# A change to a kernel

A Trainium2 kernel in Tile for eight cores. Each change is traced through the code before it is run; then its result is given, and at the end why.

## The inputs

From the reference program:

~~~python
D_MODEL = 1024
BATCH = 1
SEQ = 2048
DEPTH = 1
N_MIXERS = 2
MEM_LEN = 256
GDN_HEADS = 8
GDN_HEAD_DIM = D_MODEL // GDN_HEADS
GDN_WIDTH = GDN_HEADS * GDN_HEAD_DIM
CONV_WIDTH = 4
CHUNK = 64
DIFF_HEADS = 8
DIFF_HEAD_DIM = D_MODEL // (2 * DIFF_HEADS)
DIFF_WIDTH = 2 * DIFF_HEADS * DIFF_HEAD_DIM
Q_BLOCK = 128
MEM_HEADS = 4
MEM_HEAD_DIM = 128
MEM_WIDTH = MEM_HEADS * MEM_HEAD_DIM
D_FF = 4 * D_MODEL
ALPHA = (2.0 * DEPTH) ** 0.25
BETA_INIT = (8.0 * DEPTH) ** -0.25
LN_EPS = 1e-5
RMS_EPS = 1e-6
GDN_IN = 4 * GDN_WIDTH + 2 * GDN_HEADS + MEM_WIDTH
DIFF_IN = 3 * DIFF_WIDTH + MEM_WIDTH
GDN_CAT = GDN_WIDTH + MEM_WIDTH
DIFF_CAT = DIFF_WIDTH + MEM_WIDTH
kernel_name = 'hybrid_gdn_diffattn_memxattn_deepnorm'
_drawn_inputs = setup_float32
def setup_float32(seed: int = 0) -> dict:
    key = jax.random.key(0)
    ks = iter(jax.random.split(key, 40))
    nrm = lambda shape, s: jax.random.normal(next(ks), shape, jnp.float32) * s
    gain = lambda n: 1.0 + nrm((n,), 0.02)
    bias = lambda n: nrm((n,), 0.02)
    d = D_MODEL
    inp = {}
    inp['x'] = nrm((BATCH, SEQ, d), 1.0)
    inp['mem'] = nrm((BATCH, MEM_LEN, d), 1.0)
    inp['mem_ln_g'] = gain(d)
    inp['mem_ln_b'] = bias(d)
    inp['w_mem_kv'] = nrm((d, 2 * MEM_WIDTH), d ** -0.5)
    inp['l0_w_in'] = nrm((d, GDN_IN), d ** -0.5)
    inp['l0_conv_w'] = nrm((CONV_WIDTH, 3 * GDN_WIDTH), CONV_WIDTH ** -0.5)
    inp['l0_a_log'] = jnp.log(jax.random.uniform(next(ks), (GDN_HEADS,), jnp.float32, 1.0, 16.0))
    dt = jnp.exp(jax.random.uniform(next(ks), (GDN_HEADS,), jnp.float32, math.log(1e-3), math.log(1e-1)))
    inp['l0_dt_bias'] = dt + jnp.log(-jnp.expm1(-dt))
    inp['l0_gate_norm_w'] = gain(GDN_HEAD_DIM)
    inp['l0_w_out'] = nrm((GDN_CAT, d), GDN_CAT ** -0.5 * BETA_INIT)
    inp['l0_ln1_g'] = gain(d)
    inp['l0_ln1_b'] = bias(d)
    inp['l0_w_ff1'] = nrm((d, D_FF), d ** -0.5)
    inp['l0_w_ff2'] = nrm((D_FF, d), D_FF ** -0.5 * BETA_INIT)
    inp['l0_ln2_g'] = gain(d)
    inp['l0_ln2_b'] = bias(d)
    inp['l1_w_in'] = nrm((d, DIFF_IN), d ** -0.5)
    inp['l1_lambda_q1'] = nrm((DIFF_HEAD_DIM,), 0.1)
    inp['l1_lambda_k1'] = nrm((DIFF_HEAD_DIM,), 0.1)
    inp['l1_lambda_q2'] = nrm((DIFF_HEAD_DIM,), 0.1)
    inp['l1_lambda_k2'] = nrm((DIFF_HEAD_DIM,), 0.1)
    inp['l1_subln_w'] = gain(2 * DIFF_HEAD_DIM)
    inp['l1_w_out'] = nrm((DIFF_CAT, d), DIFF_CAT ** -0.5 * BETA_INIT)
    inp['l1_ln1_g'] = gain(d)
    inp['l1_ln1_b'] = bias(d)
    inp['l1_w_ff1'] = nrm((d, D_FF), d ** -0.5)
    inp['l1_w_ff2'] = nrm((D_FF, d), D_FF ** -0.5 * BETA_INIT)
    inp['l1_ln2_g'] = gain(d)
    inp['l1_ln2_b'] = bias(d)
    return inp
def setup_float32(seed=0):
    import zlib
    import numpy as np
    out = dict(_drawn_inputs(seed))
    spreads = {}
    factors = {'mem_ln_g': 8.0,
     'mem_ln_b': 29.39,
     'l0_gate_norm_w': 26.736,
     'l0_ln1_g': 2.709,
     'l0_ln1_b': 2.8,
     'l0_ln2_g': 8.084,
     'l0_ln2_b': 8.148}
    for name, (base, spread) in spreads.items():
        noise = np.random.default_rng([zlib.crc32(name.encode()), seed]).standard_normal(out[name].shape)
        drawn = base * np.exp(spread * noise) if base else spread * noise
        out[name] = __import__('jax').numpy.asarray(drawn.astype(out[name].dtype))
    for name, factor in factors.items():
        out[name] = (out[name] * factor).astype(out[name].dtype)
    return out
def setup_inputs():
    return {k: jnp.asarray(v).astype(jnp.bfloat16) for k, v in setup_float32(0).items()}
~~~

## The kernel

This version passes the check below.

~~~python
import numpy as np
import concourse.bass as bass
import concourse.tile as tile
from concourse import mybir
from concourse.replica_groups import get_cc_xor_peer_info
from concourse.kernels.custom_comms.mesh import (
    tile_mesh_allgather_device,
    tile_mesh_alltoall_device,
)
F32 = mybir.dt.float32
BF = mybir.dt.bfloat16
ALU = mybir.AluOpType
ACTF = mybir.ActivationFunctionType
AX = mybir.AxisListType
ALPHA = 2.0 ** 0.25
GROUPS = [list(range(8))]
def input_shard_spec():
    return {}
def _consts():
    p = np.arange(128)
    c64 = np.arange(64)
    loc = p % 64
    blk = p // 64
    c = {}
    c["ident"] = np.eye(128)
    c["gt"] = ((p[:, None] > p[None, :]) & (blk[:, None] == blk[None, :])) * 1.0
    c["le"] = ((p[:, None] <= p[None, :]) & (blk[:, None] == blk[None, :])) * 1.0
    c["blk0"] = np.repeat((blk == 0)[:, None], 128, 1) * 1.0
    c["blk1"] = np.repeat((blk == 1)[:, None], 128, 1) * 1.0
    c["le64"] = (loc[:, None] <= c64[None, :]) * 1.0
    c["lt64n"] = (loc[:, None] < c64[None, :]) * -1.0
    c["eye64"] = (loc[:, None] == c64[None, :]) * 1.0
    for s in (1, 2, 4, 8, 16, 32):
        same = (loc[:, None] // (2 * s)) == (c64[None, :] // (2 * s))
        m = same & ((loc[:, None] % (2 * s)) < s) & ((c64[None, :] % (2 * s)) >= s)
        c["lev%d" % s] = m * 1.0
    return c
MASK_CONSTS = ["gt", "le", "blk0", "blk1"]
BF_CONSTS = ["le64", "lt64n", "ident", "eye64", "lev1", "lev2", "lev4", "lev8", "lev16", "lev32"]
def kernel(tc, ins, outs):
    nc = tc.nc
    V, S, P, T, SP = nc.vector, nc.scalar, nc.gpsimd, nc.tensor, nc.sync
    x = ins["x"][0]
    out = outs[0][0]
    w_in = ins["l0_w_in"].rearrange("(k p) n -> p k n", p=128)
    pid = SP.partition_id()
    from contextlib import ExitStack
    with ExitStack() as es:
        cp = es.enter_context(tc.tile_pool(name="cp", bufs=1))
        sp = es.enter_context(tc.tile_pool(name="sp", bufs=1))
        mp = es.enter_context(tc.tile_pool(name="mp", bufs=1))
        pp = es.enter_context(tc.tile_pool(name="pp", bufs=1, space=bass.MemoryType.PSUM))
        KB = 1024
        def mt_(off, shape, dt, name):
            return mp.tile(shape, dt, offset=int(off * KB), name=name)
        slots = {}
        def region(base, items):
            o = base
            for nm, kb, n in items:
                slots[nm] = [o, kb, n, 0]
                o += kb * n
            return o
        def rot(nm, shape, dt):
            s = slots[nm]
            off = s[0] + s[1] * (s[3] % s[2])
            s[3] += 1
            return mt_(off, shape, dt, nm)
        region(56, [("r0", 4, 1), ("hT", 8, 1), ("x10", 2, 1), ("x1T0", 2, 1), ("yo0", 1, 2)])
        slots["pr"] = [56, 1, 4, 0]
        region(56, [("mem", 4, 1), ("mlT", 4, 1), ("mkv", 4, 1), ("mv", 2, 1), ("mq", 2, 1), ("mine", 0.5, 1)])
        assert region(74, [("xt", 2, 4), ("xT", 8, 2), ("xoT", 2, 2), ("mg", 2, 1), ("mb", 2, 1)]) <= 106
        assert region(106, [("e", 2, 2), ("t1", 1, 2), ("acc", 2, 1), ("wA", 8, 1), ("wmq", 8, 1), ("wkv", 2, 1), ("pre", 1.03125, 6)]) <= 138.25
        GB = 138.25
        gend = region(GB, [
            ("kT", 1, 2), ("qT", 1, 1), ("vT", 1, 1),
            ("gle", 1, 1), ("D", 0.5, 1), ("DnS", 0.5, 2), ("DI", 0.5, 2), ("egr", 1, 2),
            ("kd", 1, 1), ("nkg", 1, 1), ("qd", 1, 1),
            ("nL", 0.5, 1), ("AT", 0.5, 1), ("Cs", 0.5, 6), ("TT", 0.5, 2), ("TM", 0.5, 2), ("Y", 0.5, 2),
            ("zg", 1, 4), ("sqq", 1, 2), ("t2", 1, 3),
            ("kdB", 2, 2), ("AB", 1, 2), ("MT", 2, 2), ("QT", 1, 2), ("vt", 1, 2),
        ])
        region(GB + 32, [("r1", 4, 1), ("x11", 2, 1), ("x1T1", 2, 1), ("yo1", 1, 2)])
        for h in range(2):
            slots["rel%d" % h] = [slots["yo%d" % h][0], 1, 2, 0]
        def psum(tag, bufs, cols=512, dt=F32):
            return pp.tile([128, cols], dt, tag=tag, bufs=bufs, name="ps_" + tag)
        mm_state = {"next": 0, "fix": None}
        def mmps(cols=512, dt=F32):
            b = mm_state["fix"]
            if b is None:
                b = mm_state["next"]
                mm_state["next"] = 1 - b
            return psum("mm%d" % b, 1, cols, dt)
        def on_bank(b, f, *a):
            mm_state["fix"] = b
            f(*a)
            mm_state["fix"] = None
        def fps(cols=512, dt=F32):
            return psum("f", 2, cols, dt)
        def lps(cols=512, dt=F32):
            return psum("l", 2, cols, dt)
        SB = psum("S", 1)
        def tiny(nm, q, n):
            return (psum("o", 1, n) if nm == "p4o" else fps(n))[:]
        cn = _consts()
        import ml_dtypes
        arr = np.concatenate([cn[k] for k in MASK_CONSTS], 1).astype(ml_dtypes.bfloat16)
        tmask = nc.inline_tensor(np.ascontiguousarray(arr), name="cmask")
        cmask = cp.tile([128, arr.shape[1]], BF, name="cmask")
        arrb = np.concatenate([cn[k] for k in BF_CONSTS], 1).astype(ml_dtypes.bfloat16)
        tb = nc.inline_tensor(np.ascontiguousarray(arrb), name="cbf")
        cbf = cp.tile([128, arrb.shape[1]], BF, name="cbf")
        C = {}
        o = 0
        for k in MASK_CONSTS:
            C[k] = cmask[:, o : o + cn[k].shape[1]]
            o += cn[k].shape[1]
        o = 0
        for k in BF_CONSTS:
            C[k] = cbf[:, o : o + cn[k].shape[1]]
            o += cn[k].shape[1]
        SP.dma_start(out=cbf[:], in_=tb[:, :])
        ident = C["ident"]
        xts = {}
        def load_x(q):
            for t in range(4):
                xx = rot("xt", [128, 1024], BF)
                i = q * 4 + t
                (SP if q or t % 2 == 0 else S).dma_start(out=xx[:], in_=x[i * 128 : (i + 1) * 128, :])
                xts[i] = xx
        load_x(0)
        wA = rot("wA", [128, 8, 512], BF)
        def load_wA(j):
            SP.dma_start(out=wA[:, :, j * 128 : (j + 1) * 128], in_=w_in[:, :, bass.ds(pid * 128 + j * 1024, 128)])
        gw = cp.tile([128, 1], BF, name="gw")
        S.dma_start(out=gw[:], in_=ins["l0_gate_norm_w"].rearrange("(p o) -> p o", o=1))
        load_wA(1)
        cw = cp.tile([128, 3, 4], BF, name="cw")
        for j in range(3):
            SP.dma_start(
                out=cw[:, j, :],
                in_=ins["l0_conv_w"][:, bass.ds(pid * 128 + j * 1024, 128)].rearrange("t c -> c t"),
            )
        wab = cp.tile([128, 8, 2], BF, name="wab")
        for j in range(2):
            SP.dma_start(out=wab[:, :, j : j + 1], in_=w_in[:, :, bass.ds(pid + 4096 + 8 * j, 1)])
        sc2 = cp.tile([128, 2], BF, name="sc2")
        SP.dma_start(out=sc2[:, 0:1], in_=ins["l0_a_log"][bass.ds(pid, 1)].partition_broadcast(128))
        SP.dma_start(out=sc2[:, 1:2], in_=ins["l0_dt_bias"][bass.ds(pid, 1)].partition_broadcast(128))
        SP.dma_start(out=cmask[:], in_=tmask[:, :])
        load_wA(0)
        load_wA(2)
        load_wA(3)
        S.preload_act_table_set("exp_and_others")
        ones_b = cp.tile([128, 128], BF, name="ones_b")
        V.memset(ones_b[:], 1.0)
        warm = psum("o", 1, 128)
        for _ in range(24):
            T.matmul(warm[:], lhsT=ones_b[:], rhs=ones_b[:], start=True, stop=True)
        hp = cp.tile([128, 4], F32, name="hp")
        V.memset(hp[:], 0.5)
        hm = cp.tile([128, 4], F32, name="hm")
        V.memset(hm[:], -0.5)
        def after(inst, earlier):
            tc.add_manual_dep(
                inst.ins,
                earlier.ins.name,
                mybir.DependencyInfo(mybir.DependencyClass.NoSync, mybir.DependencyReason.DATA),
                reason="order",
            )
        cwf = cp.tile([128, 12], F32, name="cwf")
        dg = cp.tile([128, 8, 128], BF, name="dg")
        nea = cp.tile([128, 1], F32, name="nea")
        dtb = cp.tile([128, 1], F32, name="dtb")
        hgw = cp.tile([128, 1], F32, name="hgw")
        def setup(prev):
            first = V.tensor_copy(cwf[:], cw[:].rearrange("p a b -> p (a b)"))
            after(first, prev)
            for j in (4, 5, 6, 7, 0, 1, 2, 3):
                (V if j // 4 == 1 else P).tensor_scalar(dg[:, j, :], ident, cwf[:, j : j + 1], None, ALU.mult)
            S.activation(nea[:], sc2[:, 0:1], ACTF.Exp)
            V.tensor_scalar(nea[:], nea[:], -1.0, None, ALU.mult)
            V.tensor_copy(dtb[:], sc2[:, 1:2])
            after(V.tensor_scalar(hgw[:], gw[:], 0.5, None, ALU.mult), prev)
        eye4 = C["eye64"].unsqueeze(1).broadcast_to([128, 4, 64])
        kdBs = [rot("kdB", [128, 4, 2, 128], BF) for _ in range(2)]
        ABs = [rot("AB", [128, 4, 2, 64], BF) for _ in range(2)]
        for i in range(2):
            P.memset(kdBs[i][:], 0.0)
            P.memset(ABs[i][:], 0.0)
        def fl(t):
            return t[:].rearrange("p a b -> p (a b)")
        def silu2(dst, ps):
            e = rot("e", [128, 512], F32)
            S.activation(e[:], ps[:], ACTF.Tanh, scale=0.5)
            V.scalar_tensor_tensor(dst, e[:], 1.0, ps[:], ALU.add, ALU.mult)
        pre = {}
        zgs = {}
        zparts = {}
        z_fill = {}
        abs_ = {}
        xg = {}
        def gather_x():
            own = own_xT(1)
            every = mt_(24, [128, 8, 1024], BF, "xg")
            tile_mesh_allgather_device(tc, every[:], own[:].rearrange("p k c -> p (k c)"), "R p f -> S p R f", replica_groups=GROUPS)
            xg["v"] = every[:].rearrange("p r (k c) -> p r k c", k=8)
        def own_xT(h):
            ps = mmps(1024, BF)
            pv = ps[:].rearrange("p (k c) -> p k c", k=8)
            for k in range(8):
                T.transpose(pv[:, k, :], M["xo"][h][:, k * 128 : (k + 1) * 128], ident)
            M["xoT", h] = rot("xoT", [128, 8, 128], BF)
            S.copy(M["xoT", h][:], pv)
            return M["xoT", h]
        def front(q):
            if q < 2:
                xT = rot("xT", [128, 8, 512], BF)
                def cols_of(k):
                    return xT[:, k, :]
                def tok_of(t, k):
                    return xT[:, k, t * 128 : (t + 1) * 128]
            else:
                def cols_of(k):
                    return xg["v"][:, 4 * (q - 2) : 4 * (q - 2) + 4, k, :]
                def tok_of(t, k):
                    return xg["v"][:, 4 * (q - 2) + t, k, :]
            for t in range(4 if q < 2 else 0):
                ps = mmps(1024, BF)
                pv = ps[:].rearrange("p (k c) -> p k c", k=8)
                for k in range(8):
                    T.transpose(pv[:, k, :], xts[q * 4 + t][:, k * 128 : (k + 1) * 128], ident)
                dst = xT[:, :, t * 128 : (t + 1) * 128]
                if t == 2 and q or q == 0 and t % 2:
                    vcopy = V.tensor_copy(dst, pv)
                else:
                    S.copy(dst, pv)
            if q == 0:
                setup(vcopy)
            pab = tiny("ab", q, 8).rearrange("p (t c) -> p t c", c=2)
            for t in range(4):
                for k in range(8):
                    T.matmul(pab[:, t, :], lhsT=tok_of(t, k), rhs=wab[:, k, :], start=(k == 0), stop=(k == 7))
            ab = sp.tile([128, 4, 2], F32, tag="ab", bufs=2, name="ab")
            V.tensor_copy(ab[:], pab)
            abs_[q] = ab
            def pj_steps(j, ps):
                dst = ps[:] if q < 2 else ps[:].rearrange("p (r c) -> p r c", r=4)
                for k in range(8):
                    yield T.matmul(dst, lhsT=wA[:, k, j * 128 : (j + 1) * 128], rhs=cols_of(k), start=(k == 0), stop=(k == 7))
            def pj(j):
                ps = mmps()
                for _ in pj_steps(j, ps):
                    pass
                return ps
            def z_steps(b):
                ps = psum("mm%d" % b, 1)
                yield from pj_steps(3, ps)
                zgs[q] = rot("zg", [128, 512], BF)
                silu2(zgs[q][:], ps)
            z_fill[q] = z_steps
            def zpart():
                ps = pj(3)
                zgs[q] = rot("zg", [128, 512], BF)
                silu2(zgs[q][:], ps)
            zparts[q] = zpart
            for j in (1, 0, 2):
                ps = pj(j)
                if True:
                    pt = rot("pre", [128, 515], BF)
                    if q == 0:
                        V.memset(pt[:, 0:3], 0.0)
                    else:
                        P.tensor_copy(pt[:, 0:3], pre[q - 1, j][:, 512:515])
                    S.copy(pt[:, 3:], ps[:])
                    pre[q, j] = pt
        def gates(q):
            ab = abs_[q]
            def small(nm, bufs=1):
                return sp.tile([128, 4], F32, tag=nm, bufs=bufs, name=nm)
            y = small("gy")
            V.tensor_scalar(y[:], ab[:, :, 0], dtb[:], None, ALU.add)
            na = small("gna")
            V.tensor_scalar(na[:], y[:], -1.0, None, ALU.mult)
            V.tensor_tensor(na[:], na[:], y[:], ALU.min)
            u = small("ge")
            S.activation(u[:], na[:], ACTF.Exp)
            p1 = small("gp1")
            V.tensor_scalar(p1[:], u[:], 1.0, None, ALU.add)
            l = small("gl")
            V.tensor_tensor(l[:], u[:], u[:], ALU.mult)
            V.scalar_tensor_tensor(l[:], l[:], -0.3068528, u[:], ALU.mult, ALU.add)
            for _ in range(2):
                E = small("gE")
                S.activation(E[:], l[:], ACTF.Exp, scale=-1.0)
                V.tensor_tensor(E[:], E[:], p1[:], ALU.mult)
                V.scalar_tensor_tensor(l[:], l[:], -1.0, E[:], ALU.add, ALU.add)
            V.scalar_tensor_tensor(l[:], y[:], 0.0, l[:], ALU.max, ALU.add)
            g = small("gg", 2)
            V.tensor_scalar(g[:], l[:], nea[:], None, ALU.mult)
            beta = small("beta", 2)
            S.activation(beta[:], ab[:, :, 1], ACTF.Tanh, scale=0.5)
            V.tensor_scalar(beta[:], beta[:], 0.125, 0.125, ALU.mult, ALU.add)
            ghl = sp.tile([128, 2, 4], BF, tag="ghl", bufs=2, name="ghl")
            V.tensor_copy(ghl[:, 0, :], g[:])
            V.tensor_tensor(ghl[:, 1, :], g[:], ghl[:, 0, :], ALU.subtract)
            pc = tiny("pc", q, 16)
            for i, nm in enumerate(["le", "gt", "blk0", "blk1"]):
                for u in range(2):
                    T.matmul(pc[:, i * 4 : (i + 1) * 4], lhsT=C[nm], rhs=ghl[:, u, :], start=(u == 0), stop=(u == 1))
            ec = sp.tile([128, 4, 4], F32, tag="ec", bufs=3, name="ec")
            S.activation(fl(ec), pc, ACTF.Exp)
            gl = rot("gle", [128, 2, 256], BF)
            P.tensor_tensor(
                gl[:].rearrange("p u (t c) -> p (u t) c", c=64),
                C["le64"].unsqueeze(1).broadcast_to([128, 8, 64]),
                ghl[:].rearrange("p u t -> p (u t)").unsqueeze(2).broadcast_to([128, 8, 64]),
                ALU.mult,
            )
            pd = fps(256)
            for u in range(2):
                T.matmul(pd[:], lhsT=C["gt"], rhs=gl[:, u, :], start=(u == 0), stop=(u == 1))
            D = rot("D", [128, 4, 64], BF)
            S.activation(fl(D), pd[:], ACTF.Exp)
            DnM = rot("DnS", [128, 4, 64], BF)
            DI = rot("DI", [128, 4, 64], BF)
            P.tensor_tensor(DnM[:], D[:], C["lt64n"].unsqueeze(1).broadcast_to([128, 4, 64]), ALU.mult)
            P.tensor_tensor(DI[:], D[:], C["le64"].unsqueeze(1).broadcast_to([128, 4, 64]), ALU.mult)
            nkg = small("nkgc", 2)
            V.tensor_scalar(nkg[:], ec[:, 0, :], -1.0, None, ALU.mult)
            def mk_egr():
                egr = rot("egr", [128, 4, 2, 64], BF)
                pr = fps()
                for a in range(2):
                    for u in range(2):
                        T.matmul(pr[:, a * 256 : a * 256 + 256], lhsT=C["blk%d" % a], rhs=gl[:, u, :], start=(u == 0), stop=(u == 1))
                S.activation(egr[:].rearrange("p t a b -> p a t b"), pr[:].rearrange("p (a t b) -> p a t b", a=2, b=64), ACTF.Exp)
                return egr
            return dict(ec=ec, mk_egr=mk_egr, DnM=DnM, DI=DI, nkg=nkg, beta=beta)
        GA = {}
        def gA(q):
            def conv_silu(j):
                a = rot("qT kT vT".split()[j], [128, 512], BF)
                if j == 2:
                    acc = rot("acc", [128, 512], F32)
                    V.tensor_scalar(acc[:], pre[q, j][:, 3:515], cwf[:, 11:12], None, ALU.mult)
                    for w in range(3):
                        V.scalar_tensor_tensor(acc[:], pre[q, j][:, w : w + 512], cwf[:, 8 + w : 9 + w], acc[:], ALU.mult, ALU.add)
                    silu2(a[:], acc)
                    return a
                ps = fps()
                for w in range(4):
                    T.matmul(ps[:], lhsT=dg[:, j * 4 + w, :], rhs=pre[q, j][:, w : w + 512], start=(w == 0), stop=(w == 3))
                silu2(a[:], ps)
                return a
            kT = conv_silu(1)
            G = gates(q)
            pK = fps(256)
            for t in range(4):
                for a in range(2):
                    cs = slice(t * 128 + a * 64, t * 128 + a * 64 + 64)
                    T.matmul(pK[a * 64 : a * 64 + 64, t * 64 : t * 64 + 64], lhsT=kT[:, cs], rhs=kT[:, cs], start=True, stop=True)
            sq = rot("t1", [128, 512], BF)
            V.tensor_tensor(sq[:], kT[:], kT[:], ALU.mult)
            p4 = tiny("p4k", q, 4)
            for t in range(4):
                T.matmul(p4[:, t : t + 1], lhsT=sq[:, t * 128 : (t + 1) * 128], rhs=ones_b[:, 0:1], start=True, stop=True)
            vsc = sp.tile([128, 4], F32, tag="vsc", bufs=2, name="vsc")
            V.tensor_scalar(vsc[:], p4, 0.25, 1e-6, ALU.mult, ALU.add)
            bet = sp.tile([128, 4], F32, tag="bet", bufs=2, name="bet")
            V.reciprocal(bet[:], vsc[:])
            V.tensor_tensor(bet[:], bet[:], G["beta"][:], ALU.mult)
            P.tensor_tensor(vsc[:], vsc[:], hp[:], ALU.pow)
            bkd = sp.tile([128, 4], F32, tag="bkdc", bufs=2, name="bkdc")
            V.tensor_tensor(bkd[:], G["ec"][:, 1, :], bet[:], ALU.mult)
            betb = bet[:].unsqueeze(2).broadcast_to([128, 4, 64])
            V.tensor_tensor(G["DnM"][:], G["DnM"][:], betb, ALU.mult)
            P.tensor_tensor(G["DI"][:], G["DI"][:], betb, ALU.mult)
            nL = rot("nL", [128, 4, 64], BF)
            V.tensor_tensor(nL[:], pK[:].rearrange("p (a b) -> p a b", b=64), G["DnM"][:], ALU.mult)
            qT = conv_silu(0)
            sqq = rot("sqq", [128, 512], BF)
            S.activation(sqq[:], qT[:], ACTF.Square, scale=0.128)
            pQ = fps(256)
            for t in range(4):
                for a in range(2):
                    cs = slice(t * 128 + a * 64, t * 128 + a * 64 + 64)
                    T.matmul(pQ[a * 64 : a * 64 + 64, t * 64 : t * 64 + 64], lhsT=kT[:, cs], rhs=qT[:, cs], start=True, stop=True)
            AT = rot("AT", [128, 4, 64], BF)
            V.tensor_tensor(AT[:], pQ[:].rearrange("p (a b) -> p a b", b=64), G["DI"][:], ALU.mult)
            pk = fps(512, BF)
            for t in range(4):
                T.transpose(pk[:, t * 128 : (t + 1) * 128], kT[:, t * 128 : (t + 1) * 128], ident)
            kd = rot("kd", [128, 4, 128], BF)
            nkg = rot("nkg", [128, 4, 128], BF)
            pk3 = pk[:].rearrange("p (a b) -> p a b", a=4)
            V.tensor_tensor(kd[:], pk3, bkd[:].unsqueeze(2).broadcast_to([128, 4, 128]), ALU.mult)
            V.tensor_tensor(nkg[:], pk3, G["nkg"][:].unsqueeze(2).broadcast_to([128, 4, 128]), ALU.mult)
            vT = conv_silu(2)
            pv = fps(512, BF)
            for t in range(4):
                T.transpose(pv[:, t * 128 : (t + 1) * 128], vT[:, t * 128 : (t + 1) * 128], ident)
            vt = rot("vt", [128, 4, 128], BF)
            V.tensor_tensor(vt[:], pv[:].rearrange("p (a b) -> p a b", a=4), vsc[:].unsqueeze(2).broadcast_to([128, 4, 128]), ALU.mult)
            egr = G["mk_egr"]()
            qd = rot("qd", [128, 512], BF)
            P.tensor_tensor(qd[:], qT[:], egr[:].rearrange("p a b c -> p (a b c)"), ALU.mult)
            GA[q] = dict(G=G, vt=vt, sqq=sqq, nL=nL, AT=AT, kd=kd, nkg=nkg, qd=qd)
        def gL(q, filler=(), n1=2, n2=2):
            filler = iter(filler)
            def fill(n, prev):
                for u in range(n):
                    i = next(filler, None)
                    if i is None:
                        return
                    if u == 0:
                        after(i, prev)
            A = GA[q]
            nL, AT, kd, nkg, qd = A["nL"], A["AT"], A["kd"], A["nkg"], A["qd"]
            Cs = {}
            for s in (1, 2, 4, 8, 16, 32):
                Cs[s] = rot("Cs", [128, 4, 64], BF)
                (V if s < 4 else P).tensor_tensor(Cs[s][:], nL[:], C["lev%d" % s].unsqueeze(1).broadcast_to([128, 4, 64]), ALU.mult)
            def mm64(ps, L, R):
                for t in range(4):
                    for a in range(2):
                        r = slice(a * 64, a * 64 + 64)
                        last = T.matmul(ps[r, t * 64 : t * 64 + 64], lhsT=L[r, t, :], rhs=R(r, t), start=True, stop=True)
                return last
            TT = rot("TT", [128, 4, 64], BF)
            V.tensor_tensor(TT[:], Cs[1][:], eye4, ALU.add)
            pX = lps(256)
            mm64(pX, TT, lambda r, t: C["eye64"][r, :])
            TM = rot("TM", [128, 4, 64], BF)
            S.copy(fl(TM), pX[:])
            for s in (2, 4, 8, 16, 32):
                pX = lps(256)
                cT = TM
                last = mm64(pX, Cs[s], lambda r, t: cT[r, t, :])
                fill(n1, last)
                Y = rot("Y", [128, 4, 64], BF)
                V.tensor_tensor(Y[:], pX[:].rearrange("p (a b) -> p a b", b=64), eye4, ALU.add)
                pT = lps(256)
                last = mm64(pT, TT, lambda r, t: Y[r, t, :])
                TM2 = rot("TM", [128, 4, 64], BF)
                S.copy(fl(TM2), pT[:])
                if s < 32:
                    pT2 = lps(256)
                    cTT = TT
                    last = mm64(pT2, Y, lambda r, t: cTT[r, t, :])
                    TT = rot("TT", [128, 4, 64], BF)
                    V.tensor_copy(fl(TT), pT2[:])
                fill(n2, last)
                TM = TM2
            for _ in filler:
                pass
            kdB, AB = kdBs[q % 2], ABs[q % 2]
            pf = lps()
            for t in range(4):
                for a in range(2):
                    r = slice(a * 64, a * 64 + 64)
                    T.matmul(pf[r, t * 128 : t * 128 + 128], lhsT=TM[r, t, :], rhs=kd[r, t, :], start=True, stop=True)
            pf3 = pf[:].rearrange("p (a b) -> p a b", a=4)
            S.copy(kdB[0:64, :, 0, :], pf3[0:64])
            V.tensor_copy(kdB[64:128, :, 1, :], pf3[64:128])
            pf = lps(256)
            mm64(pf, TM, lambda r, t: AT[r, t, :])
            pf3 = pf[:].rearrange("p (a b) -> p a b", a=4)
            S.copy(AB[0:64, :, 0, :], pf3[0:64])
            V.tensor_copy(AB[64:128, :, 1, :], pf3[64:128])
            MT = rot("MT", [128, 8, 128], BF)
            QT = rot("QT", [128, 8, 64], BF)
            for t in range(4):
                pm = lps(384)
                T.matmul(pm[:, 0:256], lhsT=nkg[:, t, :], rhs=kdB[:, t, :, :].rearrange("p a b -> p (a b)"), start=True, stop=True)
                T.matmul(pm[:, 256:384], lhsT=nkg[:, t, :], rhs=AB[:, t, :, :].rearrange("p a b -> p (a b)"), start=True, stop=True)
                S.copy(MT[:, 2 * t : 2 * t + 2, :].rearrange("p a b -> p (a b)"), pm[:, 0:256])
                V.tensor_tensor(QT[:, 2 * t : 2 * t + 2, :].rearrange("p a b -> p (a b)"), pm[:, 256:384], qd[:, t * 128 : t * 128 + 128], ALU.add)
            A.update(MT=MT, QT=QT, kdB=kdB, AB=AB)
        st = {"S": None}
        oT = {}
        og = {}
        def gB(q):
            A = GA[q]
            G, vt, MT, QT, kdB, AB = A["G"], A["vt"], A["MT"], A["QT"], A["kdB"], A["AB"]
            if q % 2 == 0:
                og[q // 2] = sp.tile([128, 8, 128], BF, tag="ogt", name="ogt")
            ogt = og[q // 2]
            po = psum("o", 1)
            for i in range(8):
                t, a = i // 2, i % 2
                oc = po[:, i * 64 : i * 64 + 64]
                Sp = st["S"]
                first = Sp is None
                sl = (q * 8 + i) % 3
                pS = SB[:, sl * 128 : sl * 128 + 128]
                T.matmul(pS, lhsT=kdB[:, t, a, :], rhs=vt[:, t, :], start=True, stop=first)
                if not first:
                    T.matmul(pS, lhsT=MT[:, i, :], rhs=Sp[:], start=False, stop=True)
                Sn = sp.tile([128, 128], BF, tag="Sst", bufs=3, name="Sst")
                if first:
                    V.tensor_copy(Sn[:], pS)
                else:
                    V.scalar_tensor_tensor(Sn[:], Sp[:], G["ec"][:, 2 + a, t : t + 1], pS, ALU.mult, ALU.add)
                T.matmul(oc, lhsT=vt[:, t, :], rhs=AB[:, t, a, :], start=True, stop=first)
                if not first:
                    T.matmul(oc, lhsT=Sp[:], rhs=QT[:, i, :], start=False, stop=True)
                st["S"] = Sn
            sq = rot("t2", [128, 512], BF)
            S.activation(sq[:], po[:], ACTF.Square)
            oz = rot("t2", [128, 512], BF)
            V.tensor_tensor(oz[:], po[:], zgs[q][:], ALU.mult)
            p4 = tiny("p4o", q, 4)
            for t in range(4):
                cs = slice(t * 128, t * 128 + 128)
                T.matmul(p4[:, t : t + 1], lhsT=A["sqq"][:, cs], rhs=ones_b[:, 0:1], start=True, stop=False)
                T.matmul(p4[:, t : t + 1], lhsT=sq[:, cs], rhs=ones_b[:, 0:1], start=False, stop=True)
            ro = sp.tile([128, 4], F32, tag="ro", bufs=2, name="ro")
            V.tensor_scalar(ro[:], p4, 1.0 / 128, 5.12e-10, ALU.mult, ALU.add)
            P.tensor_tensor(ro[:], ro[:], hm[:], ALU.pow)
            dgo = rot("t2", [128, 4, 128], BF)
            V.tensor_tensor(dgo[:], ident.unsqueeze(1).broadcast_to([128, 4, 128]), ro[:].unsqueeze(2).broadcast_to([128, 4, 128]), ALU.mult)
            p2 = psum("o", 1)
            T.matmul(p2[:], lhsT=ones_b[:], rhs=fl(dgo), start=True, stop=True)
            n = q % 2
            V.scalar_tensor_tensor(ogt[:, n * 4 : n * 4 + 4, :].rearrange("p a b -> p (a b)"), oz[:], hgw[:], p2[:], ALU.mult, ALU.mult)
            if n == 1:
                oa = sp.tile([128, 8, 128], BF, tag="oa", name="oa")
                tile_mesh_alltoall_device(tc, oa[:], ogt[:], replica_groups=GROUPS)
                oT[q // 2] = oa
        def layer_norm(r, g, b, dst):
            stt = sp.tile([128, 2, 6], F32, tag="bst", bufs=2, name="bst")
            for i in range(2):
                V.bn_stats(stt[:, i, :], r[:, i * 512 : (i + 1) * 512])
            ag = sp.tile([128, 2], F32, tag="bag", bufs=2, name="bag")
            V.bn_aggr(ag[:], stt[:].rearrange("p a b -> p (a b)"))
            rs = sp.tile([128, 1], F32, tag="brs", bufs=2, name="brs")
            V.tensor_scalar(rs[:], ag[:, 1:2], 1e-5, None, ALU.add)
            P.tensor_tensor(rs[:], rs[:], hm[:, 0:1], ALU.pow)
            nm = sp.tile([128, 1], F32, tag="bnm", bufs=2, name="bnm")
            V.tensor_scalar(nm[:], ag[:, 0:1], rs[:], -1.0, ALU.mult, ALU.mult)
            for i in range(2):
                c = slice(i * 512, (i + 1) * 512)
                d = dst[i][:] if isinstance(dst, list) else dst[:, c]
                S.activation(d, r[:, c], ACTF.Identity, bias=nm[:], scale=rs[:])
                V.tensor_tensor(d, d, g[:, c], ALU.mult)
                V.tensor_tensor(d, d, b[:, c], ALU.add)
        mT = {}
        M = {}
        bc = {}
        def bload(t, n):
            SP.dma_start(out=t[:], in_=ins[n][:].partition_broadcast(128))
            return t
        M["xo"] = [None, None]
        def load_xo(h):
            t = sp.tile([128, 1024], BF, tag="xo%d" % h, name="xo")
            SP.dma_start(out=t[:], in_=x[bass.ds(pid * 128 + h * 1024, 128), :])
            M["xo"][h] = t
        def load_mem():
            M["mem"] = rot("mem", [128, 2, 1024], BF)
            SP.dma_start(out=M["mem"][:], in_=ins["mem"][0].rearrange("(t p) d -> p t d", p=128))
            M["g"] = bload(rot("mg", [128, 1024], BF), "mem_ln_g")
            M["b"] = bload(rot("mb", [128, 1024], BF), "mem_ln_b")
            M["wkv"] = rot("wkv", [128, 8, 128], BF)
            SP.dma_start(out=M["wkv"][:], in_=ins["w_mem_kv"].rearrange("(k p) n -> p k n", p=128)[:, :, bass.ds(pid * 128, 128)])
            M["wmq"] = rot("wmq", [128, 8, 512], BF)
            SP.dma_start(out=M["wmq"][:], in_=w_in[:, :, 4112:4624])
            for n in ["l0_ln1_g", "l0_ln1_b", "l0_ln2_g", "l0_ln2_b"]:
                bc[n] = bload(cp.tile([128, 1024], BF, tag="bc_" + n, name="bc_" + n), n)
        def memory1():
            mem = M["mem"]
            for i in range(2):
                layer_norm(mem[:, i, :], M["g"], M["b"], mem[:, i, :])
            mlT = rot("mlT", [128, 8, 256], BF)
            for i in range(2):
                ps = mmps(1024, BF)
                pv = ps[:].rearrange("p (k c) -> p k c", k=8)
                for k in range(8):
                    T.transpose(pv[:, k, :], mem[:, i, k * 128 : (k + 1) * 128], ident)
                S.copy(mlT[:, :, i * 128 : (i + 1) * 128], pv)
            ps = mmps(256)
            for k in range(8):
                T.matmul(ps[:], lhsT=M["wkv"][:, k, :], rhs=mlT[:, k, :], start=(k == 0), stop=(k == 7))
            mine = rot("mine", [128, 256], BF)
            S.copy(mine[:], ps[:])
            mkv = rot("mkv", [128, 8, 256], BF)
            tile_mesh_allgather_device(tc, mkv[:], mine[:], "R p f -> S p R f", replica_groups=GROUPS)
            M["mkv"] = mkv
            mark = mt_(0, [128, 8], BF, "mark")
            SP.dma_start(out=mark[:], in_=mkv[:, 0, 0:8])
        def memory2():
            mkv = M["mkv"]
            mv = rot("mv", [128, 2, 4, 128], BF)
            ps = mmps(1024, BF)
            pv = ps[:].rearrange("p (m d c) -> p m d c", m=2, d=4)
            for m in range(2):
                for d in range(4):
                    T.transpose(pv[:, m, d, :], mkv[:, 4 + d, m * 128 : (m + 1) * 128], ident)
            S.copy(mv[:].rearrange("p m d c -> p (m d c)"), ps[:])
            M["mv"] = mv
        def mq_steps(b):
            mq = rot("mq", [128, 4, 256], BF)
            for d in range(0, 4, 2):
                ps = psum("mm%d" % b, 1)
                for i in range(2):
                    for h in range(2):
                        for k in range(8):
                            yield T.matmul(
                                ps[:, i * 256 + h * 128 : i * 256 + h * 128 + 128],
                                lhsT=M["wmq"][:, k, (d + i) * 128 : (d + i + 1) * 128],
                                rhs=M["xoT", h][:, k, :],
                                start=(k == 0),
                                stop=(k == 7),
                            )
                S.copy(mq[:, d : d + 2, :].rearrange("p a b -> p (a b)"), ps[:])
            M["mq"] = mq
        def memory3():
            mkv, mv, mq = M["mkv"], M["mv"], M["mq"]
            sc = 128.0 ** -0.5
            for h in range(2):
                mt = sp.tile([128, 4, 128], BF, tag="mT%d" % h, name="mT")
                mT[h] = mt
                for dd in range(2):
                    ps = mmps()
                    p3 = ps[:].rearrange("p (a b) -> p a b", a=2)
                    for i in range(2):
                        T.matmul(p3[:, i, :], lhsT=mq[:, dd * 2 + i, h * 128 : (h + 1) * 128], rhs=mkv[:, dd * 2 + i, :], start=True, stop=True)
                    mx = sp.tile([128, 2], F32, tag="mx", bufs=2, name="mx")
                    V.tensor_reduce(mx[:], p3, axis=AX.X, op=ALU.max)
                    V.tensor_scalar(mx[:], mx[:], -sc, None, ALU.mult)
                    pr = rot("pr", [128, 2, 256], BF)
                    sm = sp.tile([128, 2], F32, tag="sm", bufs=2, name="sm")
                    for i in range(2):
                        S.activation(pr[:, i, :], p3[:, i, :], ACTF.Exp, bias=mx[:, i : i + 1], scale=sc, accum_out=sm[:, i : i + 1])
                    V.reciprocal(sm[:], sm[:])
                    for i in range(2):
                        V.tensor_scalar(pr[:, i, :], pr[:, i, :], sm[:, i : i + 1], None, ALU.mult)
                    pt = mmps(512, BF)
                    for i in range(2):
                        for m in range(2):
                            T.transpose(pt[:, (i * 2 + m) * 128 : (i * 2 + m + 1) * 128], pr[:, i, m * 128 : (m + 1) * 128], ident)
                    prT = rot("pr", [128, 4, 128], BF)
                    S.copy(fl(prT), pt[:])
                    pmt = mmps(256)
                    for i in range(2):
                        d = dd * 2 + i
                        for m in range(2):
                            T.matmul(pmt[:, i * 128 : (i + 1) * 128], lhsT=mv[:, m, d, :], rhs=prT[:, i * 2 + m, :], start=(m == 0), stop=(m == 1))
                    V.tensor_copy(mt[:, dd * 2 : dd * 2 + 2, :].rearrange("p a b -> p (a b)"), pmt[:])
        W = {"f1": [], "f2": []}
        f1v = ins["l0_w_ff1"].rearrange("(k p) n -> p k n", p=128)
        f2v = ins["l0_w_ff2"].rearrange("(k p) n -> p k n", p=128)
        def load_wout():
            W["wout"] = mt_(0, [128, 12, 1024], BF, "wout")
            SP.dma_start(out=W["wout"][:], in_=ins["l0_w_out"].rearrange("(k p) n -> p k n", p=128))
        def load_f1(i):
            for q in range(2):
                c = 2 * i + q
                t = mt_([74, 24][i] + 16 * q, [128, 8, 1024], BF, "f1")
                SP.dma_start(out=t[:], in_=f1v[:, :, c * 1024 : (c + 1) * 1024])
                W["f1"].append(t)
        def load_f2(i):
            for q in range(4):
                t = mt_([106, GB][i] + 8 * q, [128, 4, 1024], BF, "f2")
                SP.dma_start(out=t[:], in_=f2v[:, 16 * i + 4 * q : 16 * i + 4 * q + 4, :])
                for u in range(4):
                    W["f2"].append(t[:, u, :])
        BB = {}
        last_out = {}
        def stageB1(h):
            bps = fps if h else mmps
            oa, mt, xo = oT[h], mT[h], M["xo"][h]
            r = rot("r%d" % h, [128, 1024], F32)
            for n in range(2):
                c = slice(n * 512, (n + 1) * 512)
                ps = bps()
                for k in range(12):
                    kk = (k + 8) % 12
                    l = mt[:, kk - 8, :] if kk >= 8 else oa[:, kk, :]
                    last_out[h] = T.matmul(ps[:], lhsT=l, rhs=W["wout"][:, kk, c], start=(k == 0), stop=(k == 11))
                V.scalar_tensor_tensor(r[:, c], xo[:, c], ALPHA, ps[:], ALU.mult, ALU.add)
            x1 = rot("x1%d" % h, [128, 1024], BF)
            layer_norm(r, bc["l0_ln1_g"], bc["l0_ln1_b"], x1)
            x1T = rot("x1T%d" % h, [128, 8, 128], BF)
            ps = bps(1024, BF)
            for k in range(8):
                T.transpose(ps[:, k * 128 : (k + 1) * 128], x1[:, k * 128 : (k + 1) * 128], ident)
            S.copy(fl(x1T), ps[:])
            BB[h] = (x1, x1T)
        hTs = {}
        r2s = {}
        def ff1(h, lo, hi):
            x1, x1T = BB[h]
            if lo == 0:
                hTs[h] = rot("hT", [128, 32, 128], BF)
            hT = hTs[h]
            for f in range(lo, hi):
                ps = mmps()
                for j in range(4):
                    for k in range(8):
                        T.matmul(ps[:, j * 128 : (j + 1) * 128], lhsT=W["f1"][f // 2][:, k, (f % 2 * 4 + j) * 128 : (f % 2 * 4 + j + 1) * 128], rhs=x1T[:, k, :], start=(k == 0), stop=(k == 7))
                rl = rot("rel%d" % h, [128, 512], BF)
                S.activation(rl[:], ps[:], ACTF.Relu)
                V.tensor_tensor(hT[:, f * 4 : f * 4 + 4, :].rearrange("p a b -> p (a b)"), rl[:], rl[:], ALU.mult)
        def cols(h):
            return [(0, 512), (512, 1024)] if h == 0 else [(0, 512), (512, 768), (768, 1024)]
        def ff2(h, half, prev=None):
            hT = hTs[h]
            if half == 0:
                r2s[h] = [lps(), lps()] if h == 0 else [lps(), lps(256), mmps(256)]
            for n, (lo, hi) in enumerate(cols(h)):
                for k in range(16 * half, 16 * half + 16):
                    i = T.matmul(r2s[h][n][:], lhsT=hT[:, k, :], rhs=W["f2"][k][:, lo:hi], start=(k == 0), stop=(k == 31))
                    if prev is not None and k == 16 * half:
                        after(i, prev)
        def last_norm(r, st_parts, g, b, yo):
            ag = sp.tile([128, 2], F32, tag="bag", bufs=2, name="bag")
            V.bn_aggr(ag[:], st_parts)
            rs = sp.tile([128, 1], F32, tag="brs", bufs=2, name="brs")
            V.tensor_scalar(rs[:], ag[:, 1:2], 1e-5, None, ALU.add)
            P.tensor_tensor(rs[:], rs[:], hm[:, 0:1], ALU.pow)
            nm = sp.tile([128, 1], F32, tag="bnm", bufs=2, name="bnm")
            V.tensor_scalar(nm[:], ag[:, 0:1], -1.0, None, ALU.mult)
            V.scalar_tensor_tensor(r[:, 0:512], r[:, 0:512], nm[:], g[:, 0:512], ALU.add, ALU.mult)
            V.scalar_tensor_tensor(yo[0][:], r[:, 0:512], rs[:], b[:, 0:512], ALU.mult, ALU.add)
            nm2 = sp.tile([128, 1], F32, tag="bnm2", bufs=1, name="bnm2")
            P.tensor_tensor(nm2[:], nm[:], rs[:], ALU.mult)
            S.activation(yo[1][:], r[:, 512:1024], ACTF.Identity, bias=nm2[:], scale=rs[:])
            V.tensor_tensor(yo[1][:], yo[1][:], g[:, 512:1024], ALU.mult)
            V.tensor_tensor(yo[1][:], yo[1][:], b[:, 512:1024], ALU.add)
        def finish(h):
            x1, pss = BB[h][0], r2s[h]
            r2 = rot("r%d" % h, [128, 1024], F32)
            cl = cols(h)
            stt = sp.tile([128, 3, 6], F32, tag="bst3", bufs=1, name="bst3") if h else None
            for n, (lo, hi) in enumerate(cl):
                V.scalar_tensor_tensor(r2[:, lo:hi], x1[:, lo:hi], ALPHA, pss[n][:], ALU.mult, ALU.add)
                if h:
                    V.bn_stats(stt[:, n, :], r2[:, lo:hi])
            yo = [rot("yo%d" % h, [128, 512], BF) for _ in range(2)]
            if h:
                last_norm(r2, stt[:].rearrange("p a b -> p (a b)"), bc["l0_ln2_g"], bc["l0_ln2_b"], yo)
            else:
                layer_norm(r2, bc["l0_ln2_g"], bc["l0_ln2_b"], yo)
            lands = [mt_([0, 24][h] + 8 * n, [128, 8, 512], BF, "land%d%d" % (h, n)) for n in range(2)]
            with tc.collective(replica_groups=GROUPS, shared_outs=[t[:] for t in lands], sems=2, alternate_barrier_sems=True) as c:
                for arm in tc.SwitchCoreId([mybir.EngineType.Pool], n=128):
                    rank = arm.logical % 8
                    peer = get_cc_xor_peer_info(arm.logical, rank)
                    for n in range(2):
                        c.remote_dma(
                            lands[n][:, rank, :],
                            yo[n][:],
                            remote_sem=c.sems[n],
                            pid=peer.peer_pid,
                            routing_id=peer.peer_routing_id,
                            dma_engine_mask=peer.peer_dma_mask,
                        )
                    if rank == 0:
                        total = sum(get_cc_xor_peer_info(arm.logical + i, i).peer_dma_mask.bit_count() for i in range(8))
                        for n in range(2):
                            c.wait_inc(c.sems[n], total, acquire=[lands[n][:]])
            with tc.If(pid == 0):
                for n in range(2):
                    for i in range(2):
                        SP.dma_start(
                            out=out[h * 1024 + i * 512 : h * 1024 + (i + 1) * 512, n * 512 : (n + 1) * 512].rearrange("(r p) d -> p r d", p=128),
                            in_=lands[n][:, 4 * i : 4 * i + 4, :],
                        )
        front(0)
        load_x(1)
        load_xo(1)
        gA(0)
        load_mem()
        load_xo(0)
        front(1)
        gather_x()
        own_xT(0)
        zparts[0]()
        memory1()
        gL(0, mq_steps(1), 6, 6)
        gA(1)
        gB(0)
        load_wout()
        gL(1)
        on_bank(1, memory2)
        on_bank(0, front, 2)
        on_bank(1, memory3)
        on_bank(0, zparts[1])
        load_f1(0)
        gB(1)
        gA(2)
        on_bank(0, front, 3)
        gL(2, z_fill[2](0))
        gA(3)
        on_bank(1, stageB1, 0)
        on_bank(0, zparts[3])
        load_f1(1)
        load_f2(0)
        gB(2)
        gL(3)
        ff1(0, 0, 4)
        gB(3)
        load_f2(1)
        ff1(0, 4, 8)
        ff2(0, 0)
        stageB1(1)
        ff2(0, 1, last_out[1])
        finish(0)
        ff1(1, 0, 8)
        ff2(1, 0)
        ff2(1, 1)
        finish(1)
~~~

## The check

Each version is built for the chip and then run in the instruction-level simulator with its race detector on. The run must end, and the outputs must be finite and agree with the reference within bounds. A version can fail by a data race, a semaphore race, a deadlock, NaN or inf, wrong values, a read of memory that it has not written, or a refusal by the build. The simulator fills memory that was never written with NaN and refuses most reads of bytes that still belong to an earlier tile. Tile gives a tile its slot at its first write; tiles of one tag take their slots in the order in which the code first writes them, while other ready work may be reordered; a deadlock over slots is found when the kernel is built. The race detector takes semaphore waits and drains, with what follows from them, as order. Queue order serves between TensorE's matmuls and transposes, except in the row-tile case below; on another engine it does not order a compute instruction's write after an earlier compute instruction's read, whatever the distance. It also counts as data races, when nothing orders them, two engines on one PSUM bank and 32-partition quadrant, reads included; two matmuls from different row tiles of one tiling mode into one bank and quadrant; and two Pool instructions in which different Q7 cores both read or both write the same 16 partitions, the cores being counted from each operand's start partition. A wait on an engine's compute instruction covers its earlier compute instructions. Most reads of SBUF or PSUM bytes last written under another tensor's name are refused, padding included.

## Change 1, to the kernel above

~~~diff
--- before.py
+++ after.py
@@ -784,21 +784,20 @@
         load_wout()
         gL(1)
         on_bank(1, memory2)
+        on_bank(1, memory3)
         on_bank(0, front, 2)
-        on_bank(1, memory3)
         on_bank(0, zparts[1])
         load_f1(0)
         gB(1)
         gA(2)
         on_bank(0, front, 3)
         gL(2, z_fill[2](0))
+        on_bank(1, stageB1, 0)
         gA(3)
-        on_bank(1, stageB1, 0)
-        on_bank(0, zparts[3])
-        load_f1(1)
         load_f2(0)
         gB(2)
-        gL(3)
+        gL(3,z_fill[3](0), 1, 1)
+        load_f1(1)
         ff1(0, 0, 4)
         gB(3)
         load_f2(1)
~~~

### Trace

1. The diff, in order.
 - `on_bank(1, memory3)` moves ahead of `on_bank(0, front, 2)`: tag mm1, buffers `pr`, `mT0`, `mT1`, reads of `mkv`, `mv`, `mq`.
 - `on_bank(1, stageB1, 0)` moves ahead of `gA(3)`: tag mm1, `r0`, `x10`, `x1T0`, the `bst`/`bag`/`brs`/`bnm` tags.
 - `zparts[3]` goes; `z_fill[3](0)` feeds `gL(3, ..., 1, 1)`: tag mm0, `wA`, `xg`, `e`, `zg`.
 - `load_f1(1)` moves from before `load_f2(0)` to after `gL(3)`: bytes 24 to 56 KiB.

2. memory3. `M["mq"]` is set when `gL(0, mq_steps(1), 6, 6)` drains its filler, and `M["mv"]` by memory2 just before. So do all operands exist? Yes. `pr` rotates over 56..60 KiB, the bytes of `mem`, whose last readers are memory1's transposes. Bank 1 is fixed for memory3 and bank 0 for front(2). This move closes.

3. stageB1(0). It reads `oT[0]`, set in gB(1) when `n == 1`, which still precedes it. `mT[0]`, `wout` and `xo[0]` are earlier. `r0` is 56..60 (over `pr`), `x10` 68..70 (over `mv`), `x1T0` 70..72 (over `mq`); all their readers are in memory3. `x1T0` is written before ff1(0). Nothing in gA(3) touches these bytes, and gA(3) takes its PSUM from tag f. Closed.

4. The filler count. `pj_steps(3, ps)` yields 8 matmuls. gL's loop has 5 levels, each with fill(1) twice: matmuls 1,2 at s=2; 3,4 at s=4; 5,6 at s=8; 7,8 at s=16; the ninth `next` at s=32 runs `zgs[q] = rot("zg", ...)` and `silu2`. So `zgs[3]` is set before gB(3). The `pX`/`pT` tiles are tag l, the z output mm0: no bank is shared.

5. `xg`. Eight ranks × 1024 BF elements is 16 KiB, bytes 24..40. The z matmuls read `xg["v"][:, 4:8, k, :]`. load_f1(1) claims 24..40 and 40..56, now after those reads in the code. Closed, and the DMA feeds ff1 from f=4 on, written after it.

6. `load_f2(0)` stays ahead of `gL(3)`. Which bytes does it take? Four tiles of 4×1024×2 = 8 KiB: 106..114, 114..122, 122..130, 130..138. The region at 106 holds `e` 106..110, `t1` 110..112, `acc` 112..114, `wA` 114..122, `wmq` 122..130, `wkv` and `pre` after. So f2[0] covers both `e` slots and f2[1] covers `wA`. In the code before the change, zparts[3] came before load_f2(0); now the z work on `wA` and `e` comes after it.

7. Does `wA` alone break? A release depends on all accessors, the z matmuls in gL(3) among them. f2[1] can be held until they finish, and they need nothing from f2[1]. By itself this only delays that DMA.

8. `e`. `silu2` does `e = rot("e", [128, 512], F32)`: a new tile at 106 or 108, first written by the Tanh in gL(3), after the f2[0] DMA in code order. f2[0] needs the earlier `e`, `t1` and `acc` tiles released, the last of them in gA(3). It then owns 106..114. When is f2[0] released? Its readers are ff2(0,0) and ff2(1,0), k = 0..3; the last is ff2(1,0).

9. Following ff2(1,0) back: hT of half 1 comes from ff1(1,0,8), which needs x1T1 from stageB1(1), which needs `oT[1]`, sent in gB(3). gB(3) computes `V.tensor_tensor(oz[:], po[:], zgs[q][:], ALU.mult)` with q=3, and `zgs[3]` is written by the silu2 that needs the new `e`. So `e` waits for f2[0]'s release, which waits for ff2(1,0), which waits for `zgs[3]`, which waits for `e`. The cycle is closed.

10. Could `e` get its bytes before f2[0]? Each z matmul is tied by `after(i, prev)` to a gL(3) matmul; the eighth follows level s=16, five rounds past `nL` of gA(3). The older `e`, `t1` and `acc` uses are in gA(3), earlier in code, and the f2[0] DMA depends on nothing else but the space. It is the earlier claimant and ready first, so escape by reordering is unlikely.

11. Weighing: memory3, stageB1(0) and load_f1(1) hold. The fault met first is the wait cycle over bytes 106..114, which the build should report as a slot deadlock. A read of overwritten `wA` or `e` would be the less likely form, since releases count every accessor. The forecast is a deadlock.

Verdict before the run: it deadlocks (chance of passing: 6 in 100).

### Result

The version deadlocked.

~~~text
concourse.bass_interp.DeadlockException: Deadlock detected!
Tile land00_3219 (needed by I-3223, InstRemoteDMABroadcastHostgenTriggerAnt from kernel.py::746) is waiting for a slot of tag 'offset=0 bytes=8192 bufs=1 align_bytes=32' of pool 'mp' (bufs=1); live tiles on the bytes of that tag's free slots: wout_1219.
Tile land01_3220 (needed by I-3223, InstRemoteDMABroadcastHostgenTriggerAnt from kernel.py::746) is waiting for a slot of tag 'offset=8192 bytes=8192 bufs=1 align_bytes=32' of pool 'mp' (bufs=1); live tiles on the bytes of that tag's free slots: wout_1219.
Tile ps_mm0_2702 (needed by I-2703, InstMatmult from kernel.py::701) is waiting for a slot of tag 'mm0' of pool 'pp' (bufs=1); all of that tag's slots are held by ps_mm0_2495.
Tile e_2637 (needed by I-2638, InstActivation from kernel.py::195) is waiting for a slot of tag 'offset=110592 bytes=2048 bufs=1 align_bytes=32' of pool 'mp' (bufs=1); live tiles on the bytes of that tag's free slots: f2_2382.
Tile ps_o_2899 (needed by I-2900, InstMatmult from kernel.py::516) is waiting for a slot of tag 'o' of pool 'pp' (bufs=1); all of that tag's slots are held by ps_o_2846.
If the tiles on a line above must be live at the same time, raise bufs= for their tag or give some of them another tag.
If tiles on the same bytes must be live at the same time, give one of them other bytes, for example with offset= or a larger ring window.
Core 0, ins I-2639, InstTensorScalarPtr from kernel.py::196 deadlocked waiting for instruction I-2638, InstActivation from kernel.py::195 to complete in instruction I-2639
Core 0, ins I-2704, InstMatmult from kernel.py::701 deadlocked waiting for instruction I-2703, InstMatmult from kernel.py::701 to start in instruction I-2704
Core 0, ins I-2705, InstMatmult from kernel.py::701 deadlocked waiting for instruction I-2704, InstMatmult from kernel.py::701 to start in instruction I-2705
[cut]
~~~

## Trying a fix

Step 9 found it: `e_2637`, the second `e` slot at 110592 bytes (108 KiB), needed by the Tanh I-2638, is blocked by `f2_2382` on 106..114. `load_f2(0)` must follow the last `silu2`, in `gL(3,z_fill[3](0), 1, 1)`; that also frees `wA`.

~~~diff
--- before.py
+++ after.py
@@ -795,8 +795,8 @@
         on_bank(1, stageB1, 0)
         gA(3)
-        load_f2(0)
         gB(2)
         gL(3,z_fill[3](0), 1, 1)
         load_f1(1)
+        load_f2(0)
         ff1(0, 0, 4)
         gB(3)
~~~

After gL(3) nothing written later uses `e`, `t1`, `acc`, `wA`, `wmq`, `wkv` or `pre`, so 106..138 can pass to the four f2 tiles and they can live until ff2(1, 0). The list W["f2"] keeps its order, and ff2(0, 0) comes later. `zg` has four slots and mm0 is freed by `silu2`. A second fault hidden by the first, in the moved stageB1(0) or memory3, remains the small risk. Chance of passing: 90 in 100.

The patched version passed the check.

The pass confirms that `load_f2(0)` before the last `silu2` was the fault and that the other waits followed from it; the patched version was not run on a chip. It cures the fault and keeps the filler. It writes all four f2 loads after gB(2) and gL(3) in the code. Only the tile on 106..114 closes the cycle, so moving that load alone, with the order of `W["f2"]` kept, is another place to mend, untested.

## Why change 1 failed

The deciding rule is Tile's slot release on fixed offsets: a tile gets its bytes at its first write, and a later tile on them waits for all accessors of the earlier one. It is a deadlock when one of those accessors needs the later tile's result. Before the change, `on_bank(0, zparts[3])` stood ahead of `load_f2(0)`, so the last `e` was used before f2 claimed the bytes.

The trace in hindsight. The forecast was right. Steps 6 to 9 decided it, and they hold. Step 8's "the last of them in gA(3)" holds too: gA(3) calls `silu2` three times, so the latest tile on each `e` slot before `load_f2(0)` is one of its own. Step 10's open doubt, whether `e` could get its bytes before f2, is settled: the f2 tile held them.

The first run left steps 2, 3 and 5 open. The patched version keeps those moves and passes, which bears them out. It also keeps the filler of step 4, so the filler was not at fault, only its place after the load. Step 7's view of `wA`, a delay and no more, was not tested alone, since the patch moves that load as well. Step 11's alternative, a read of overwritten bytes, did not occur.

To carry over. When work is moved past a load at a fixed offset, list every scratch tile that the work allocates, not only its operands, and check whether the loaded tile covers those bytes and whether its release depends on that work's result.
